# Semaphore waits on PE before the rotated retention keys are transposed into the shared `cb` PSUM banks

A Trainium2 kernel in raw Bass, reviewed for correctness before it was run.

## The reference

~~~python
import numpy as np
import jax
import jax.numpy as jnp
from jax import lax
D_MODEL = 1024
BATCH = 1
SEQ = 512
DEPTH = 1
RET_HEADS = 4
RET_QK_DIM = 128
RET_V_DIM = 256
MLSTM_HEADS = 4
MLSTM_QK_DIM = 128
MLSTM_V_DIM = 256
CONV_WIDTH = 4
CHUNK = 128
ROPE_BASE = 10000.0
N_GROUPS = 4
EXPERTS_PER_GROUP = 8
N_EXPERTS = N_GROUPS * EXPERTS_PER_GROUP
TOP_K = 2
D_EXPERT = 512
MOE_BLOCK = 128
NORM_EPS = 1e-6
RET_QK = RET_HEADS * RET_QK_DIM
RET_V = RET_HEADS * RET_V_DIM
M_QK = MLSTM_HEADS * MLSTM_QK_DIM
M_V = MLSTM_HEADS * MLSTM_V_DIM
IN_SPLITS = (RET_QK, RET_QK, RET_V, RET_V, M_QK, M_QK, M_V, M_V, MLSTM_HEADS, MLSTM_HEADS, D_MODEL, D_MODEL)
D_IN = RET_QK * 2 + RET_V * 2 + M_QK * 2 + M_V * 2 + MLSTM_HEADS * 2 + D_MODEL * 2
kernel_name = "hybrid_retention_mlstm_hmoe"
def split_points(widths):
    pts, acc = [], 0
    for w in widths[:-1]:
        acc += w
        pts.append(acc)
    return pts
def rms_norm(x, w):
    xf = x.astype(jnp.float32)
    y = xf * lax.rsqrt(jnp.mean(xf * xf, axis=-1, keepdims=True) + NORM_EPS)
    return (y * w.astype(jnp.float32)).astype(x.dtype)
def head_rms_norm(xh):
    B, S, H, d = xh.shape
    y = xh * lax.rsqrt(jnp.mean(xh * xh, axis=-1, keepdims=True) + NORM_EPS)
    return y.reshape(B, S, H * d)
def rotary(x, positions):
    d = x.shape[-1]
    inv_freq = 1.0 / (ROPE_BASE ** (jnp.arange(0, d, 2, dtype=jnp.float32) / d))
    ang = positions.astype(jnp.float32)[:, None] * inv_freq[None, :]
    cos = jnp.cos(ang)[None, :, None, :]
    sin = jnp.sin(ang)[None, :, None, :]
    x1, x2 = jnp.split(x, 2, axis=-1)
    return jnp.concatenate([x1 * cos - x2 * sin, x2 * cos + x1 * sin], axis=-1)
def to_chunks(t):
    B, S, H, d = t.shape
    return t.reshape(B, S // CHUNK, CHUNK, H, d).transpose(1, 0, 3, 2, 4)
def from_chunks(t):
    nc, B, H, L, d = t.shape
    return t.transpose(1, 0, 3, 2, 4).reshape(B, nc * L, H, d)
def retention_chunkwise(q, k, v, log_gamma):
    B, S, H, dk = q.shape
    dv = v.shape[-1]
    idx = jnp.arange(CHUNK, dtype=jnp.float32)
    rel = idx[:, None] - idx[None, :]
    causal = rel >= 0
    decay_mask = jnp.where(causal[None], jnp.exp(log_gamma[:, None, None] * jnp.where(causal, rel, 0.0)[None]), 0.0)
    q_decay = jnp.exp(log_gamma[:, None] * (idx + 1.0)[None, :])
    k_decay = jnp.exp(log_gamma[:, None] * (CHUNK - 1.0 - idx)[None, :])
    chunk_decay = jnp.exp(log_gamma * CHUNK)
    def step(R, inp):
        qi, ki, vi = inp
        s = jnp.einsum('bhld,bhmd->bhlm', qi, ki) * decay_mask[None]
        o = (jnp.einsum('bhlm,bhme->bhle', s, vi)
             + jnp.einsum('bhld,bhde->bhle', qi, R) * q_decay[None, :, :, None])
        R = (R * chunk_decay[None, :, None, None]
             + jnp.einsum('bhld,bhle->bhde', ki * k_decay[None, :, :, None], vi))
        return R, o
    R0 = jnp.zeros((B, H, dk, dv), jnp.float32)
    _, o = lax.scan(step, R0, (to_chunks(q), to_chunks(k), to_chunks(v)))
    return from_chunks(o)
def mlstm_chunkwise(q, k, v, i_pre, f_pre):
    B, S, H, dk = q.shape
    dv = v.shape[-1]
    nc = S // CHUNK
    log_f = jax.nn.log_sigmoid(f_pre)
    gate_chunks = lambda g: g.reshape(B, nc, CHUNK, H).transpose(1, 0, 3, 2)
    causal = jnp.tril(jnp.ones((CHUNK, CHUNK), dtype=bool))
    def step(carry, inp):
        C, n, m = carry
        qi, ki, vi, ii, lfi = inp
        b = jnp.cumsum(lfi, axis=-1)
        a = b + m[..., None]
        dmat = jnp.where(causal, b[..., :, None] - b[..., None, :] + ii[..., None, :], -jnp.inf)
        m_t = jnp.maximum(a, jnp.max(dmat, axis=-1))
        w_inter = jnp.exp(a - m_t)
        s = jnp.einsum('bhld,bhmd->bhlm', qi, ki) * jnp.exp(dmat - m_t[..., None])
        num = jnp.einsum('bhlm,bhme->bhle', s, vi) + jnp.einsum('bhld,bhde->bhle', qi, C) * w_inter[..., None]
        den = jnp.sum(s, axis=-1) + jnp.einsum('bhld,bhd->bhl', qi, n) * w_inter
        h = num / jnp.maximum(jnp.abs(den), jnp.exp(-m_t))[..., None]
        b_last = b[..., -1]
        g = b_last[..., None] - b + ii
        m_new = jnp.maximum(b_last + m, jnp.max(g, axis=-1))
        keep = jnp.exp(b_last + m - m_new)
        wk = ki * jnp.exp(g - m_new[..., None])[..., None]
        C = C * keep[..., None, None] + jnp.einsum('bhld,bhle->bhde', wk, vi)
        n = n * keep[..., None] + jnp.sum(wk, axis=-2)
        return (C, n, m_new), h
    carry0 = (jnp.zeros((B, H, dk, dv), jnp.float32), jnp.zeros((B, H, dk), jnp.float32),
              jnp.zeros((B, H), jnp.float32))
    _, h = lax.scan(step, carry0, (to_chunks(q), to_chunks(k), to_chunks(v), gate_chunks(i_pre), gate_chunks(log_f)))
    return from_chunks(h)
def causal_depthwise_conv(u, w, b):
    y = lax.conv_general_dilated(u, w.astype(u.dtype), window_strides=(1,), padding=[(w.shape[0] - 1, 0)],
                                 dimension_numbers=('NWC', 'WIO', 'NWC'), feature_group_count=u.shape[-1])
    return y + b.astype(u.dtype)
def hybrid_mixer(h, positions, w_in, ret_gn_w, w_ret_branch, conv_w, conv_b, b_i, b_f, mlstm_gn_w,
                 w_mlstm_branch, w_out):
    B, S, _ = h.shape
    f32 = jnp.float32
    proj = h @ w_in
    (r_q, r_k, r_v, r_g, m_q, m_k, m_v, m_o, m_i, m_f, gate_r, gate_m) = jnp.split(proj, split_points(IN_SPLITS), axis=-1)
    log_gamma = jnp.log(1.0 - 2.0 ** (-5.0 - jnp.arange(RET_HEADS, dtype=f32)))
    rq = rotary(r_q.reshape(B, S, RET_HEADS, RET_QK_DIM).astype(f32), positions)
    rk = rotary(r_k.reshape(B, S, RET_HEADS, RET_QK_DIM).astype(f32), positions) * (RET_QK_DIM ** -0.5)
    rv = r_v.reshape(B, S, RET_HEADS, RET_V_DIM).astype(f32)
    ret = head_rms_norm(retention_chunkwise(rq, rk, rv, log_gamma))
    ret = ret * ret_gn_w.astype(f32) * jax.nn.silu(r_g.astype(f32))
    y_ret = ret.astype(h.dtype) @ w_ret_branch
    qk = jax.nn.silu(causal_depthwise_conv(jnp.concatenate([m_q, m_k], axis=-1), conv_w, conv_b))
    mq, mk = jnp.split(qk, 2, axis=-1)
    mq = mq.reshape(B, S, MLSTM_HEADS, MLSTM_QK_DIM).astype(f32)
    mk = mk.reshape(B, S, MLSTM_HEADS, MLSTM_QK_DIM).astype(f32) * (MLSTM_QK_DIM ** -0.5)
    mv = m_v.reshape(B, S, MLSTM_HEADS, MLSTM_V_DIM).astype(f32)
    i_pre = m_i.astype(f32) + b_i.astype(f32)
    f_pre = m_f.astype(f32) + b_f.astype(f32)
    hm = mlstm_chunkwise(mq, mk, mv, i_pre, f_pre).reshape(B, S, M_V) * jax.nn.sigmoid(m_o.astype(f32))
    hm = head_rms_norm(hm.reshape(B, S, MLSTM_HEADS, MLSTM_V_DIM)) * mlstm_gn_w.astype(f32)
    y_m = hm.astype(h.dtype) @ w_mlstm_branch
    merged = jax.nn.sigmoid(gate_r) * y_ret + jax.nn.sigmoid(gate_m) * y_m
    return merged @ w_out
def hierarchical_moe(h, w_group, b_group, w_expert_router, b_expert_router, w_gate, w_up, w_down):
    B, S, D = h.shape
    T = B * S
    xt = h.reshape(T, D)
    xf = xt.astype(jnp.float32)
    group_prob = jax.nn.softmax(xf @ w_group.astype(jnp.float32) + b_group.astype(jnp.float32), axis=-1)
    g_w, g_idx = lax.top_k(group_prob, 1)
    e_logits = (xf @ w_expert_router.astype(jnp.float32) + b_expert_router.astype(jnp.float32)).reshape(T, N_GROUPS, EXPERTS_PER_GROUP)
    sel_logits = e_logits[jnp.arange(T), g_idx[:, 0]]
    top_logits, e_idx = lax.top_k(sel_logits, TOP_K)
    e_w = jax.nn.softmax(top_logits, axis=-1)
    weights = g_w * e_w
    expert_id = g_idx * EXPERTS_PER_GROUP + e_idx
    A = T * TOP_K
    P = A + N_EXPERTS * MOE_BLOCK
    n_blocks = P // MOE_BLOCK
    flat_e = expert_id.reshape(A).astype(jnp.int32)
    flat_tok = jnp.repeat(jnp.arange(T, dtype=jnp.int32), TOP_K)
    flat_w = weights.reshape(A)
    order = jnp.argsort(flat_e)
    se = flat_e[order]
    counts = jnp.bincount(flat_e, length=N_EXPERTS)
    padded = ((counts + MOE_BLOCK - 1) // MOE_BLOCK) * MOE_BLOCK
    start = jnp.cumsum(counts) - counts
    pend = jnp.cumsum(padded)
    pstart = pend - padded
    dest = pstart[se] + (jnp.arange(A, dtype=jnp.int32) - start[se])
    slot_tok = jnp.full((P,), T, dtype=jnp.int32).at[dest].set(flat_tok[order])
    slot_w = jnp.zeros((P,), jnp.float32).at[dest].set(flat_w[order])
    blk_start = jnp.arange(n_blocks, dtype=jnp.int32) * MOE_BLOCK
    blk_e = jnp.minimum(jnp.sum(blk_start[:, None] >= pend[None, :], axis=-1), N_EXPERTS - 1)
    x_pad = jnp.concatenate([xt, jnp.zeros((1, D), xt.dtype)], axis=0)
    xs = x_pad[slot_tok].reshape(n_blocks, MOE_BLOCK, D)
    def expert_block(args):
        xb, e = args
        return (jax.nn.silu(xb @ w_gate[e]) * (xb @ w_up[e])) @ w_down[e]
    ys = lax.map(expert_block, (xs, blk_e)).reshape(P, D)
    ys = ys * slot_w[:, None].astype(ys.dtype)
    out = jax.ops.segment_sum(ys, slot_tok, num_segments=T + 1)[:T]
    return out.reshape(B, S, D)
def setup_inputs(seed: int = 0) -> dict:
    key = jax.random.key(seed)
    ks = jax.random.split(key, 24)
    L, D = DEPTH, D_MODEL
    def nrm(k, shape, scale):
        return jax.random.normal(k, shape, jnp.float32) * scale
    return {
        "x": nrm(ks[0], (BATCH, SEQ, D), 1.0),
        "norm_mix_w": 1.0 + nrm(ks[1], (L, D), 0.02),
        "w_in": nrm(ks[2], (L, D, D_IN), D ** -0.5),
        "ret_gn_w": 1.0 + nrm(ks[3], (L, RET_V), 0.02),
        "w_ret_branch": nrm(ks[4], (L, RET_V, D), RET_V ** -0.5),
        "mlstm_conv_w": nrm(ks[5], (L, CONV_WIDTH, 1, 2 * M_QK), CONV_WIDTH ** -0.5),
        "mlstm_conv_b": nrm(ks[6], (L, 2 * M_QK), 0.01),
        "b_igate": nrm(ks[7], (L, MLSTM_HEADS), 0.1),
        "b_fgate": jnp.linspace(3.0, 6.0, MLSTM_HEADS, dtype=jnp.float32)[None, :] + nrm(ks[8], (L, MLSTM_HEADS), 0.1),
        "mlstm_gn_w": 1.0 + nrm(ks[9], (L, M_V), 0.02),
        "w_mlstm_branch": nrm(ks[10], (L, M_V, D), M_V ** -0.5),
        "w_out": nrm(ks[11], (L, D, D), D ** -0.5),
        "norm_ffn_w": 1.0 + nrm(ks[12], (L, D), 0.02),
        "w_group": nrm(ks[13], (L, D, N_GROUPS), D ** -0.5),
        "b_group": nrm(ks[14], (L, N_GROUPS), 0.01),
        "w_expert_router": nrm(ks[15], (L, D, N_EXPERTS), D ** -0.5),
        "b_expert_router": nrm(ks[16], (L, N_EXPERTS), 0.01),
        "w_gate": nrm(ks[17], (L, N_EXPERTS, D, D_EXPERT), D ** -0.5),
        "w_up": nrm(ks[18], (L, N_EXPERTS, D, D_EXPERT), D ** -0.5),
        "w_down": nrm(ks[19], (L, N_EXPERTS, D_EXPERT, D), D_EXPERT ** -0.5),
        "norm_final_w": 1.0 + nrm(ks[20], (D,), 0.02),
    }
def reference(x, norm_mix_w, w_in, ret_gn_w, w_ret_branch, mlstm_conv_w, mlstm_conv_b, b_igate, b_fgate,
              mlstm_gn_w, w_mlstm_branch, w_out, norm_ffn_w, w_group, b_group, w_expert_router,
              b_expert_router, w_gate, w_up, w_down, norm_final_w):
    positions = jnp.arange(x.shape[1], dtype=jnp.int32)
    for layer in range(DEPTH):
        h = rms_norm(x, norm_mix_w[layer])
        x = x + hybrid_mixer(h, positions, w_in[layer], ret_gn_w[layer], w_ret_branch[layer], mlstm_conv_w[layer],
                             mlstm_conv_b[layer], b_igate[layer], b_fgate[layer], mlstm_gn_w[layer],
                             w_mlstm_branch[layer], w_out[layer])
        h = rms_norm(x, norm_ffn_w[layer])
        x = x + hierarchical_moe(h, w_group[layer], b_group[layer], w_expert_router[layer], b_expert_router[layer],
                                 w_gate[layer], w_up[layer], w_down[layer])
    return rms_norm(x, norm_final_w)
_drawn_inputs = setup_inputs
def setup_inputs(seed=0):
    import zlib
    import numpy as np
    out = dict(_drawn_inputs(seed))
    spreads = {}
    factors = {'ret_gn_w': 16.858,
     'mlstm_conv_b': 4.263,
     'b_igate': 64.0,
     'mlstm_gn_w': 10.724,
     'b_group': 16.979,
     'b_expert_router': 14.912,
     'norm_final_w': 8.726,
     'norm_ffn_w': 5.019}
    for name, (base, spread) in spreads.items():
        noise = np.random.default_rng([zlib.crc32(name.encode()), seed]).standard_normal(out[name].shape)
        drawn = base * np.exp(spread * noise) if base else spread * noise
        out[name] = jnp.asarray(drawn.astype(out[name].dtype))
    for name, factor in factors.items():
        out[name] = (out[name] * factor).astype(out[name].dtype)
    return out
~~~

## The kernel before

This version failed with a data race:

~~~text
PsumBankConflict: PSUM bank conflict (core 0): PE WRITE(cb) and the earlier DVE READ(cb) both use PSUM bank 5, partitions 0-31, and nothing orders them: the earlier instruction is DVE instruction #50 and engine PE is only synchronized with DVE instructions through #47. Two engines may not access one 2048-byte PSUM bank within the same 32-partition quadrant at the same time, reads included and whether or not their bytes overlap (here partitions 0-127 on DVE and 0-127 on PE): the bank is one single-ported RAM per partition and the hardware does not arbitrate. On trn2 the NEFF runs to completion and NRT reports TRAINIUM_NC_ERROR_TYPE_PSUM_COLLISION (NRT_EXEC_COMPLETED_WITH_ERR, code 1004), a colliding read can return corrupted data and a colliding Activation or DVE write is mostly dropped; measured for every pairing of a PE write, an Activation read or write and a DVE read or write in one block, clean across quadrants and across banks. Order the two with a semaphore wait, or put them on different banks. (neuron-cc's scheduler fences such pairs, in a pass concourse does not run; Tile serializes the accesses to each PSUM bank.)
Prior Instruction I-7608 : DVE TensorTensor wait:S[rq_turned]>=2 out=[dt.float32@rqT_54_set+128:[[2048, 128], [512, 4], [1, 128]]] in=[dt.float32@cb_set+512:[[2048, 128], [1, 512]], dt.float32@kc_121_set+896:[[2031, 128], [1, 512]]] op=AluOpType.mult  update:S[rqT_ready]++1
[cut]
~~~

Parts that the change does not touch are left out, as marked.

~~~python
import concourse.bass as bass
from concourse import mybir
from contextlib import ExitStack
F32 = mybir.dt.float32
F32R = mybir.dt.float32r
F16 = mybir.dt.float16
I32 = mybir.dt.int32
ALU = mybir.AluOpType
ACT = mybir.ActivationFunctionType
AX = mybir.AxisListType
P = 128
T = 512
D = 1024
TT = T // P
KD = D // P
H = 4
DK = 128
DV = 256
DA = DV + 1
NE, NG, EG = 32, 4, 8
FE = 512
KF = FE // P
CAP = 64
ROUNDS = T // CAP
EPS = 1e-6
BIG = 1e30
NO_TOKEN = 1024
KB = 1024
C_RQ, C_RK, C_RV, C_RG = 0, 512, 1024, 2048
C_MQ, C_MK, C_MV, C_MO = 3072, 3584, 4096, 5120
C_IF, C_GR, C_GM = 6144, 6152, 7176
B_RQ, B_RK, B_RV, B_MQ, B_MK, B_MV, B_RG, B_GR, B_GM, B_MO, B_WR, B_WM, B_WO = 0, 1, 2, 4, 5, 6, 8, 10, 12, 14, 16, 18, 20
BLOCKS = 22
IN_COLS = [C_RQ, C_RK, C_RV, C_RV + 512, C_MQ, C_MK, C_MV, C_MV + 512, C_RG, C_RG + 512,
           C_GR, C_GR + 512, C_GM, C_GM + 512, C_MO, C_MO + 512]
CHANNEL_MAJOR = {B_MQ, B_MK, B_GR, B_GR + 1, B_GM, B_GM + 1, B_WR, B_WR + 1, B_WM, B_WM + 1}
MIX_PAIRS = 4 * BLOCKS
RING = 4
LEAD = RING - 1
RSTD_STEPS = 5
MIX_RAW = 3
MOE_RAW = 18
IN_FLIGHT = 4
PAIRS = NE // 2
PAIR_CHUNKS = 12
R_CHUNKS = PAIR_CHUNKS * PAIRS
LOOP_PAIRS = 2 * MOE_RAW // PAIR_CHUNKS
LAST_CHUNKS = R_CHUNKS - PAIR_CHUNKS
SP_LOOPS = (LAST_CHUNKS - MOE_RAW) // (2 * MOE_RAW)
PE_LOOPS = (PAIRS - 2) // LOOP_PAIRS
K_IDENT = 0
K_RMASK = K_IDENT + P
K_NOTYET = K_RMASK + H * P
K_BEFORE = K_NOTYET + P
K_QDEC = K_BEFORE + P
K_COS = K_QDEC + H * P
K_SIN = K_COS + TT * 64
K_KDEC = K_SIN + TT * 64
K_SLOT = K_KDEC + H
K_PRIO = K_SLOT + CAP
K_TOK = K_PRIO + NE
K_LIMIT = K_TOK + TT
K_SELH = K_LIMIT + ROUNDS - 1
K_END = K_SELH + H * P
K_ROW = K_END
K_ALL = K_ROW + T
GAMMA = [1.0 - 2.0 ** (-5.0 - h) for h in range(H)]
def hybrid_block(nc, x, norm_mix_w, w_in, ret_gn_w, w_ret, conv_w, conv_b, b_i, b_f, mlstm_gn_w, w_mlstm, w_out,
                 norm_ffn_w, w_group, b_group, w_router, b_router, w_gate, w_up, w_down, norm_final_w, consts, out):
    ctx = ExitStack()
    with ctx:
# ... lines 72 to 74 left out
        def sem(name):
            return ctx.enter_context(nc.semaphore(name))
# ... lines 77 to 175 left out
        pj = ctx.enter_context(nc.psum_tensor("pj", [P, 4, 512], F32))
        cb = ctx.enter_context(nc.psum_tensor("cb", [P, 4, 512], F32))
        x_dram = nc.dram_tensor("x_scratch", [T, D], F32).ap()
        g_dram = nc.dram_tensor("g_scratch", [1, H, T], F32).ap()
# ... lines 180 to 199 left out
        gd_out, gb_in, gmix_ok, dt_in, dt_ok, wint_ok = (sem(n) for n in (
            "G_in_dram", "G_broadcast_in", "G_by_head", "decay_exponents", "decay_ready", "inter_weight_ready"))
        rope_ok, rqT_ps, rqT_ok, rkT_ps, rkT_ok = (sem(n) for n in (
            "rotated", "rq_turned", "rqT_ready", "rk_turned", "rkT_ready"))
        r_s, r_st, r_o, r_out, r_R = (sem(n) for n in ("ret_scores", "ret_masked", "ret_products", "ret_out", "ret_state"))
# ... lines 205 to 277 left out
                        sp.dma_start(wrt[:, 4 * a:4 * a + 4, NG:36], w_router[0][rows, :].rearrange("(p k) n -> p k n", k=4)).then_inc(br_in, 16)
                        sp.dma_start(nwc[:, 4 * a:4 * a + 4], norm_ffn_w[0][rows].rearrange("(p k) -> p k", k=4)).then_inc(br_in, 16)
                    sp.dma_start(brt[:, 0:NG], b_group[0:1, :].to_broadcast([P, NG])).then_inc(br_in, 16)
                    sp.dma_start(brt[:, NG:36], b_router[0:1, :].to_broadcast([P, NE])).then_inc(br_in, 16)
                mix_chunk(n)
            def moe_chunk(m, r, i, used):
                n, kind, half, a = chunk_of(m)
                e, s = i * (2 * LOOP_PAIRS) + (2 * n + a), m % MOE_RAW
                if used:
                    if m >= IN_FLIGHT:
                        wait_chunk(sp, r, i, m - IN_FLIGHT)
                    else:
                        wait_chunk(sp, r - 1, 0, m - IN_FLIGHT + R_CHUNKS)
                    sp.sem_inc(sp_past, 1)
                    if m >= MOE_RAW:
                        wait_chunk_used(sp, r, i, m - MOE_RAW)
                    else:
                        wait_chunk_used(sp, r - 1, 0, (R_CHUNKS - 1 - s) // MOE_RAW * MOE_RAW + s)
                    sp.sem_inc(sp_past, 1)
                if kind == 2:
                    wd = w_down[0][e] if isinstance(e, int) else w_down[0][bass.ds(e, 1)].rearrange("a f d -> (a f) d")
                    sp.dma_start(raw_moe[s][:, :, :].rearrange("p (f c) n -> p f (c n)", f=2),
                                 wd.rearrange("(a p f) n -> p a f n", a=2, f=2)[:, half, :, :]).then_inc(moe_in[s], 16)
                else:
                    w = (w_gate, w_up)[kind][0]
                    wg = w[e] if isinstance(e, int) else w[bass.ds(e, 1)].rearrange("a f d -> (a f) d")
                    sp.dma_start(raw_moe[s][:, :, :],
                                 wg.rearrange("(a p k) n -> p a k n", a=2, k=4)[:, half, :, :]).then_inc(moe_in[s], 16)
            def round_chunks(r):
                if not isinstance(r, int):
                    for m in range(LAST_CHUNKS, R_CHUNKS):
                        moe_chunk(m, r - 1, 0, True)
                    for m in range(MOE_RAW):
                        moe_chunk(m, r, 0, True)
                with sp.Fori(0, SP_LOOPS, 1) as i:
                    for m in range(MOE_RAW, 3 * MOE_RAW):
                        moe_chunk(m, r, i, True)
                for m in range(MOE_RAW + SP_LOOPS * 2 * MOE_RAW, LAST_CHUNKS):
                    moe_chunk(m, r, 0, True)
            sp.wait_ge(mo_v, 8)
            moe_chunk(0, 0, 0, False)
            moe_chunk(1, 0, 0, False)
            sp.wait_ge(full[3], B_WO)
            for m in range(2, 6):
                moe_chunk(m, 0, 0, False)
            sp.wait_ge(mgl_ok, KD)
            moe_chunk(6, 0, 0, False)
            moe_chunk(7, 0, 0, False)
            for t in range(TT):
                sp.wait_ge(free[t], BLOCKS)
                sp.dma_start(x_dram[t * P:(t + 1) * P, :], x2[:, t, :]).then_inc(st_in, 16)
            for m in range(8, 16):
                moe_chunk(m, 0, 0, False)
            sp.dma_start(irow[:, :], consts[:, K_ROW:K_ALL]).then_inc(ir_in, 16)
            sp.dma_start(wfin, norm_final_w.rearrange("(a d) -> a d", a=1).to_broadcast([P, D])).then_inc(wf_in, 16)
            sp.wait_ge(lg_ps, 1)
            for m in range(16, MOE_RAW):
                moe_chunk(m, 0, 0, False)
            round_chunks(0)
            sp.wait_ge(cnt_ok, 1)
            most = sp.value_load(cnt[0:1, 0:1], min_val=0, max_val=T)
            with sp.Fori(1, ROUNDS, 1) as r:
                with sp.If(most > r * CAP):
                    round_chunks(r)
            extra = sp.value_load(cnt[0:1, 1:2], min_val=0, max_val=ROUNDS - 1)
            for m in range(LAST_CHUNKS, R_CHUNKS):
                moe_chunk(m, extra, 0, True)
            for t in range(TT):
                sp.wait_ge(fin_ok, t + 1)
                sp.dma_start(out[0][t * P:(t + 1) * P, :], x2[:, t, :]).then_inc(out_in, 16)
            sp.wait_ge(out_in, 16 * TT)
        @block.tensor
        def _(pe):
            def turn(o, i, k=P):
                return nc.tensor.transpose(o, i, kc[0:k, K_IDENT:K_IDENT + k])
            pe.wait_ge(c_in, 32)
            pe.wait_ge(v_in, 80)
            turn(cb[:, 3, 0:64], vrow[:, :], 64).then_inc(vT, 1)
            for t in range(TT):
                pe.wait_ge(xs_ok[t % 2], t // 2 + 1)
                if t == 0:
                    pe.wait_ge(vC, 1)
                for k in range(KD):
                    m = turn((pj, cb)[k // 4][:, k % 4, t * P:(t + 1) * P], xs0[:, t, k * P:(k + 1) * P])
                    if t == TT - 1:
                        m.then_inc(hT_ps, 1)
            def mix_half(b, j, half, ah, al):
                s = j % RING
                if half == 0:
                    pe.wait_ge(wl_ok, 4 * b + j + 1)
                    if b == 0:
                        pe.wait_ge(hTl_ok, 2 * j + 2)
                elif b == 0 and j == 0:
                    pe.wait_ge(hTl_ok, 4)
                for i in (2 * half, 2 * half + 1):
                    if j == 0 and b > 0:
                        pe.wait_ge(free[i], b)
                    cols = slice(i * P, (i + 1) * P)
                    for kk in range(2):
                        k = 2 * j + kk
                        if b in CHANNEL_MAJOR:
                            ops = ((wh[:, s, kk, cols], ah[:, k, :]), (wh[:, s, kk, cols], al[:, k, :]), (wl[:, s, kk, cols], ah[:, k, :]))
                        else:
                            ops = ((ah[:, k, cols], wh[:, s, kk, :]), (al[:, k, cols], wh[:, s, kk, :]), (ah[:, k, cols], wl[:, s, kk, :]))
                        for n, (lhsT, rhs) in enumerate(ops):
                            m = nc.tensor.matmul(pj[:, i, :], lhsT, rhs, start=k == 0 and n == 0, stop=k == KD - 1 and n == 2)
                    if j == 3:
                        m.then_inc(full[i], 1)
                    elif i == 3:
                        m.then_inc(pair_used, 1)
            def ret_scores(c, h):
                i, cs = 4 * c + h, slice(c * P, (c + 1) * P)
                if i == 0:
                    pe.wait_ge(rqT_ok, TT)
                    pe.wait_ge(rkT_ok, TT)
                elif i >= 2:
                    pe.wait_ge(r_out, i - 1)
                nc.tensor.matmul(cb[:, i % 2, 0:P], rkT[:, h, cs], rqT[:, h, cs], start=True, stop=True).then_inc(r_s, 1)
            def ret_products(c, h):
                i, cs, hv = 4 * c + h, slice(c * P, (c + 1) * P), slice(h * DV, (h + 1) * DV)
                pe.wait_ge(r_st, i + 1)
                m = nc.tensor.matmul(cb[:, i % 2, P:P + DV], st[:, i % 2, :], rvo[:, c, hv], start=True, stop=c == 0)
                if c > 0:
                    pe.wait_ge(r_R, i - 3)
                    m = nc.tensor.matmul(cb[:, i % 2, P:P + DV], rqT[:, h, cs], Rst[:, h, :], start=False, stop=True)
                if c < TT - 1:
                    if i >= 2:
                        pe.wait_ge(r_R, i - 1)
                    m = nc.tensor.matmul(cb[:, 2 + i % 2, 0:DV], rkn[:, c, h * P:(h + 1) * P], rvo[:, c, hv], start=True, stop=True)
                m.then_inc(r_o, 1)
            def ml_scores(c, h):
                i, cs = 4 * c + h, slice(c * P, (c + 1) * P)
                if i == 0:
                    pe.wait_ge(r_out, 16)
                    pe.wait_ge(r_R, 12)
                    pe.wait_ge(mqk_ok, 8)
                elif i >= 2:
                    pe.wait_ge(m_h, i - 1)
                    pe.wait_ge(m_C, min(i - 1, 12))
                nc.tensor.matmul(cb[:, i % 2, 0:P], mkT[:, h, cs], mqT[:, h, cs], start=True, stop=True)
                turn(cb[:, 2 + i % 2, 0:P], mkT[:, h, cs]).then_inc(m_s, 1)
            def ml_products(c, h):
                i, cs = 4 * c + h, slice(c * P, (c + 1) * P)
                pe.wait_ge(m_st, i + 1)
                m = nc.tensor.matmul(cb[:, i % 2, P:P + DA], st[:, i % 2, :], mva[:, c, h, :], start=True, stop=c == 0)
                if c > 0:
                    pe.wait_ge(m_C, i - 3)
                    pe.wait_ge(wq_ok, H)
                    m = nc.tensor.matmul(cb[:, i % 2, P:P + DA], gbc[:, h, cs], Cst[:, h, :], start=False, stop=True)
                pe.wait_ge(m_wk, i + 1)
                if c < TT - 1:
                    m = nc.tensor.matmul(cb[:, 2 + i % 2, P:P + DA], wk[:, i % 2, :], mva[:, c, h, :], start=True, stop=True)
                m.then_inc(m_o, 1)
            def turn_out(n, src):
                if n == 0:
                    pe.wait_ge(m_h, 16)
                    pe.wait_ge(ret_ok, 16)
                elif n >= 4:
                    pe.wait_ge(tr_l, n - 3)
                if n in (8, 12):
                    pe.wait_ge(hm_ok, (n - 4) // 4)
                for t in range(TT):
                    m = turn(cb[:, n % 4, t * P:(t + 1) * P], src(t, n % KD))
                m.then_inc(tr_ps, 1)
            def gate_columns(a):
                if a == 0:
                    pe.wait_ge(grow_ok, 1)
                    pe.wait_ge(rqT_ok, TT)
                for c in range(TT):
                    turn(cb[:, 3, a * 16 + c * 4:a * 16 + c * 4 + 4], grow[:, (3, 2, 4)[a], c * P:(c + 1) * P], H)
                if a == 2:
                    pe.wait_ge(gmix_ok, 1)
                    nc.tensor.matmul(cb[:, 3, 48:80], onesq[0:H, :], gmix[:, :, :, :].rearrange("k a h c -> k (a h c)"),
                                     start=True, stop=True).then_inc(gtiny, 1)
            for b in range(BLOCKS):
                act = (hTh, hTl) if b < B_WR else (retTh, retTl) if b < B_WM else (mixTh, mixTl) if b < B_WO else (mrgTh, mrgTl)
                if b == B_RK:
                    pe.wait_ge(gwl_ok, 2)
                    for k in range(KD):
                        for n, (w_, a_) in enumerate(((wgh, hTh), (wgh, hTl), (wgl, hTh))):
                            m = nc.tensor.matmul(cb[:, 3, :], w_[:, k, :], a_[:, k, :], start=k == 0 and n == 0, stop=k == KD - 1 and n == 2)
                    m.then_inc(g_ps, 1)
                if b == B_WR:
                    pe.wait_ge(tr_l, KD)
                if b == B_WM:
                    pe.wait_ge(tr_l, 2 * KD)
                for j in range(4):
                    if b == B_WO:
                        pe.wait_ge(mgl_ok, 2 * j + 2)
                    mix_half(b, j, 0, *act)
                    if B_MQ <= b < B_RG:
                        ret_scores(b - B_MQ, j)
                    if B_RG <= b < B_GM:
                        ml_scores(b - B_RG, j)
                    if b in (B_GM, B_GM + 1):
                        turn_out(4 * (b - B_GM) + j, lambda t, n: rvo[:, t, n * P:(n + 1) * P])
                    if b in (B_WR, B_WR + 1):
                        turn_out(8 + 4 * (b - B_WR) + j, lambda t, n: mva[:, t, n // 2, (n % 2) * P:(n % 2 + 1) * P])
                    if b == B_RV + 1:
                        pe.wait_ge(rope_ok, TT + j + 1)
                        if j == 0:
                            pe.wait_ge(rqT_ok, 1)
                        if j == 3:
                            pe.wait_ge(gcol_ok, 1)
                        for h in range(H):
                            m = turn(cb[:, j, h * P:(h + 1) * P], rkn[:, j, h * P:(h + 1) * P])
                        m.then_inc(rkT_ps, 1)
                        if j in (1, 2):
                            gate_columns(2 * j - 2)
                    mix_half(b, j, 1, *act)
                    if b == B_RV:
                        pe.wait_ge(rope_ok, j + 1)
                        if j == 3:
                            pe.wait_ge(grow_a, 2)
                        for h in range(H):
                            m = turn(cb[:, j, h * P:(h + 1) * P], rqn[:, j, h * P:(h + 1) * P])
                        m.then_inc(rqT_ps, 1)
                    if b == B_RV + 1 and j == 1:
                        gate_columns(1)
                    if B_MQ <= b < B_RG:
                        ret_products(b - B_MQ, j)
                    if B_RG <= b < B_GM:
                        ml_products(b - B_RG, j)
            def turn_stream(t):
                pe.wait_ge(free[t], BLOCKS)
                for half in range(2):
                    bank = cb[:, 2 * t + half, :] if t < 2 else pj[:, 2 * t + half - TT, :]
                    for k in range(4):
                        m = turn(bank[:, k * P:(k + 1) * P], x2[:, t, 512 * half + k:512 * (half + 1):4])
                    m.then_inc(h2T_ps, 1)
            def logits(t):
                pe.wait_ge(h2T_v, t + 1)
                pe.wait_ge(h2T_a, t + 1)
                for k in range(KD):
                    m = nc.tensor.matmul(cb[:, 0, t * 36:(t + 1) * 36], h2T[:, k, t * P:(t + 1) * P], wrt[:, k, :], start=k == 0, stop=k == KD - 1)
                return m
            pe.wait_ge(tr_l, 2 * KD)
            for t in range(3):
                turn_stream(t)
            pe.wait_ge(wrt_ok, 1)
            logits(0)
            turn_stream(3)
            for t in range(1, TT):
                m = logits(t)
            m.then_inc(lg_ps, 1)
            pe.wait_ge(hot_in, 1)
            for t in range(TT + 1):
                for t2 in range(min(t + 1, TT)):
                    m = nc.tensor.matmul(cb[:, 1, t * NE:(t + 1) * NE], (before16 if t2 == t else ones16)[:, :], hot16[:, t2 * NE:(t2 + 1) * NE],
                                         start=t2 == 0, stop=t2 == min(t, TT - 1))
            m.then_inc(pos_ps, 1)
            def turn_x(N, part):
                if part == 0:
                    pe.wait_ge(gat, N * 16 + 16)
                    pe.sem_inc(pe_past, 1)
                for k in range(4):
                    m = turn(cb[:, part, k * P:(k + 1) * P], xg[:, 512 * part + k:512 * (part + 1):4])
                m.then_inc(xT_ps, 1)
            def gate_or_up(r, i, n, up, half):
                N, m = r * PAIRS + i * LOOP_PAIRS + n, PAIR_CHUNKS * n + 4 * up + 2 * half
                if not up:
                    pe.wait_ge(xT_ok, N * 2 + (half + 1))
                if half == 0 and (not isinstance(N, int) or N > 0):
                    pe.wait_ge((q_ok, h_ok)[up], N)
                wait_chunk(pe, r, i, m)
                wait_chunk(pe, r, i, m + 1)
                pe.sem_inc(pe_past, 1)
                for k in range(4):
                    for a in range(2):
                        mm = nc.tensor.matmul(pj[a * CAP:(a + 1) * CAP, up, :], xT[:, 4 * half + k, a * CAP:(a + 1) * CAP],
                                              raw_moe[(m + a) % MOE_RAW][:, k, :], start=half == 0 and k == 0, stop=half == 1 and k == 3)
                        if k == 3:
                            mm.then_inc((g_f, u_f)[up] if half else first_used, 1)
            def turn_h(N):
                pe.wait_ge(h_ok, N + 1)
                for f in range(KF):
                    first = 256 * (f // 2) + f % 2
                    m = turn(cb[:, 1, f * P:(f + 1) * P], sg[:, first:first + 255:2])
                m.then_inc(ht_ps, 1)
            def down(r, i, n, half):
                N, m = r * PAIRS + i * LOOP_PAIRS + n, PAIR_CHUNKS * n + 8 + 2 * half
                if half == 0:
                    pe.wait_ge(hf_ok, N + 1)
                    if not isinstance(N, int) or N > 0:
                        pe.wait_ge(yl_ok, N * 2)
                wait_chunk(pe, r, i, m)
                wait_chunk(pe, r, i, m + 1)
                pe.sem_inc(pe_past, 1)
                for n4 in range(4):
                    f, c = (n4 // 2, n4 % 2) if half == 0 else (n4 % 2, n4 // 2)
                    for a in range(2):
                        mm = nc.tensor.matmul(pj[a * CAP:(a + 1) * CAP, 2 + c, :], hf[:, 2 * half + f, a * CAP:(a + 1) * CAP],
                                              raw_moe[(m + a) % MOE_RAW][:, 2 * f + c, :], start=half == 0 and f == 0, stop=half == 1 and f == 1)
                        if f == 1 and half == 1:
                            mm.then_inc(y_f[c], 1)
                        elif f == 1 and c == 1:
                            mm.then_inc(first_used, 1)
            def product(bank, g):
                t, c = divmod(g, 2)
                nc.tensor.matmul(bank, hot[:, t * P:(t + 1) * P], yh[:, c * 512:(c + 1) * 512], start=True, stop=False)
                return nc.tensor.matmul(bank, hot[:, t * P:(t + 1) * P], yl[:, c * 512:(c + 1) * 512], start=False, stop=True)
            def combine(N, groups):
                for g in groups:
                    if g == 0:
                        pe.wait_ge(oh_ok, N + 1)
                    if g < 2:
                        pe.wait_ge(yl_ok, N * 2 + (g + 1))
                    pe.wait_ge(c_add, N * 8 + (g + 1))
                    pe.sem_inc(pe_past, 1)
                    product(cb[:, 2 + g % 2, :], g).then_inc(c_ps, 1)
            def last_pair(r):
                n = PAIRS - 1
                N = r * PAIRS + n
                gate_or_up(r, 0, n, 0, 0)
                gate_or_up(r, 0, n, 0, 1)
                gate_or_up(r, 0, n, 1, 0)
                combine(N - 1, range(0, 2))
                gate_or_up(r, 0, n, 1, 1)
                combine(N - 1, range(2, 4))
                turn_h(N)
                combine(N - 1, range(4, 8))
                down(r, 0, n, 0)
                down(r, 0, n, 1)
            def moe_round(r):
                N0 = r * PAIRS
                if not isinstance(r, int):
                    last_pair(r - 1)
                    combine(N0 - 1, range(8))
                pe.wait_ge(hot_ok, r + 1)
                for n in range(2 * TT):
                    for a in range(2):
                        m = nc.tensor.matmul(cb[a * CAP:(a + 1) * CAP, 2, 0:PAIRS], at16[:, n // TT, n % TT, :], what[:, n // TT, n % TT, a:NE:2],
                                             start=n == 0, stop=n == 2 * TT - 1)
                        if n == 2 * TT - 1:
                            m.then_inc(tab_ps, 1)
                pe.wait_ge(at_ok, r + 1)
                pe.wait_ge(ww_ok, 1)
                for n in range(2 * TT):
                    k, t = divmod(n, TT)
                    for a in range(2):
                        m = nc.tensor.matmul(cb[a * CAP:(a + 1) * CAP, 3, 0:NE], at_slot[:, k, t, :], wrhot[:, k, :, t * NE + a:(t + 1) * NE:2],
                                             start=n == 0, stop=n == 2 * TT - 1)
                        if n == 2 * TT - 1:
                            m.then_inc(wt_ps, 1)
                turn_x(N0, 0)
                turn_x(N0, 1)
                for half in range(2):
                    gate_or_up(r, 0, 0, 0, half)
                for half in range(2):
                    gate_or_up(r, 0, 0, 1, half)
                turn_x(N0 + 1, 0)
                turn_h(N0)
                down(r, 0, 0, 0)
                turn_x(N0 + 1, 1)
                down(r, 0, 0, 1)
                def pair(i, n):
                    N = N0 + i * LOOP_PAIRS + n
                    gate_or_up(r, i, n, 0, 0)
                    gate_or_up(r, i, n, 0, 1)
                    gate_or_up(r, i, n, 1, 0)
                    combine(N - 1, range(0, 2))
                    gate_or_up(r, i, n, 1, 1)
                    turn_x(N + 1, 0)
                    turn_h(N)
                    combine(N - 1, range(2, 4))
                    down(r, i, n, 0)
                    turn_x(N + 1, 1)
                    combine(N - 1, range(4, 6))
                    down(r, i, n, 1)
                    combine(N - 1, range(6, 8))
                with pe.Fori(0, PE_LOOPS, 1) as i:
                    for n in range(1, 1 + LOOP_PAIRS):
                        pair(i, n)
                for n in range(1 + LOOP_PAIRS * PE_LOOPS, PAIRS - 1):
                    pair(0, n)
            moe_round(0)
            pe.wait_ge(cnt_ok, 1)
            most = pe.value_load(cnt[0:1, 0:1], min_val=0, max_val=T)
            with pe.Fori(1, ROUNDS, 1) as r:
                with pe.If(most > r * CAP):
                    moe_round(r)
            extra = pe.value_load(cnt[0:1, 1:2], min_val=0, max_val=ROUNDS - 1)
            last_pair(extra)
            N = extra * PAIRS + (PAIRS - 1)
            pe.wait_ge(c_add, N * 8 + 2)
            pe.wait_ge(oh_ok, N + 1)
            for g in range(8):
                if g < 2:
                    pe.wait_ge(yl_ok, N * 2 + (g + 1))
                    pe.sem_inc(pe_past, 1)
                if g >= 4:
                    pe.wait_ge(fadd, g - 3)
                product((cb[:, 2, :], cb[:, 3, :], pj[:, 0, :], pj[:, 1, :])[g % 4], g).then_inc(fc_ps, 1)
        @block.scalar
        def _(act):
            chain = [0]
            def own(ins):
                chain[0] += 1
                ins.then_inc(a_own, 1)
                act.wait_ge(a_own, chain[0])
            def mix_head(q):
                n = q // 2
# ... lines 680 to 897 left out
        def _(dve):
# ... lines 899 to 903 left out
            V = nc.vector
# ... lines 905 to 937 left out
            def rq_turned(t):
                dve.wait_ge(rqT_ps, t + 1)
                V.tensor_tensor(rqT[:, :, t * P:(t + 1) * P], cb[:, t, :].rearrange("p (h l) -> p h l", h=H),
                                kc[:, K_QDEC:K_QDEC + H * P].rearrange("p (h l) -> p h l", h=H), ALU.mult).then_inc(rqT_ok, 1)
            def ret_masked(i):
                dve.wait_ge(r_s, i + 1)
# ... lines 944 to 1387 left out
_INS = ['x', 'norm_mix_w', 'w_in', 'ret_gn_w', 'w_ret_branch', 'mlstm_conv_w', 'mlstm_conv_b', 'b_igate', 'b_fgate',
        'mlstm_gn_w', 'w_mlstm_branch', 'w_out', 'norm_ffn_w', 'w_group', 'b_group', 'w_expert_router',
        'b_expert_router', 'w_gate', 'w_up', 'w_down', 'norm_final_w']
def kernel(**inputs):
# ... lines 1392 to 1397 left out
    for name in _INS:
        a = _np.ascontiguousarray(inputs[name])
        arrays[f"in_{name}_dram"] = a
        args.append(nc.dram_tensor(f"in_{name}_dram", a.shape, _mybir.dt.from_np(a.dtype), kind="ExternalInput").ap())
    arrays["in_consts_dram"] = constants()
    args.append(nc.dram_tensor("in_consts_dram", arrays["in_consts_dram"].shape, F32, kind="ExternalInput").ap())
    args.append(nc.dram_tensor("out_0_dram", (1, T, D), F32, kind="ExternalOutput").ap())
# ... lines 1405 to 1408 left out
~~~

## The change

In block `B_RV + 1` the tensor engine transposes the rotated retention keys into the four `cb` banks that held the transposed queries one block earlier. The change makes each key tile wait until the Vector engine has evacuated the query tile of the same bank, using the count in `rqT_ok`. Waiting tile by tile lets PE start on bank 0 while later query tiles are still being read, without waiting for all four at the first tile.

~~~diff
--- before.py
+++ after.py
@@ -474,10 +474,9 @@
                     if b in (B_WR, B_WR + 1):
                         turn_out(8 + 4 * (b - B_WR) + j, lambda t, n: mva[:, t, n // 2, (n % 2) * P:(n % 2 + 1) * P])
                     if b == B_RV + 1:
                         pe.wait_ge(rope_ok, TT + j + 1)
-                        if j == 0:
-                            pe.wait_ge(rqT_ok, 1)
+                        pe.wait_ge(rqT_ok, j + 1)
                         if j == 3:
                             pe.wait_ge(gcol_ok, 1)
                         for h in range(H):
                             m = turn(cb[:, j, h * P:(h + 1) * P], rkn[:, j, h * P:(h + 1) * P])
~~~

## The check

The check is the build for the chip, then a run in the instruction-level simulator with its race detector on. The run must end, and the outputs must be finite and agree with the reference within bounds. The ways it can end:

A. it passes
B. a data race: two accesses to the same memory (SBUF, PSUM or DRAM) that nothing orders, a PSUM bank conflict among them
C. a semaphore race: a wait that different increments can meet, or an increment or clear that is not ordered with a wait and can change what the wait sees
D. deadlock or hang: instructions wait on each other for ever, whether the build finds the cycle, the simulator stops, or the run times out
E. NaN or inf turns up in an output or on the way
F. wrong values: finite, but they differ from the reference by more than the check allows
G. a read of memory that was never written or still holds another tile's data, or an access out of bounds
H. the build refuses the kernel: no space, an operand or instruction that the hardware rules do not allow, or a check of the builder such as low-precision accumulation
I. the chip stops the program with an error

## The review, before the run

**The reported conflict.** The reader is `rq_turned` with `wait:S[rq_turned]>=2`, so t = 1, reading `cb[:, 1, :]`. `pj` takes banks 0-3 and `cb` takes 4-7, so this is PSUM bank 5. The PE writer is the key transpose `turn(cb[:, j, h * P:(h + 1) * P], rkn...)` at j = 1. The old code waited for `rqT_ok` only at j = 0 and only to 1. By the Trainium skill's PSUM page, two engines on one bank and quadrant collide unless something orders them.

**New counts, tile by tile.** `rq_turned(t)` increments `rqT_ok` once, on the instruction that reads bank t. The shown increments come from one in-order engine.
- j = 0: wait 1, bank 0 read by t = 0. Unchanged.
- j = 1: wait 2, so t = 1 has completed its read of bank 1. This closes the reported pair.
- j = 2: wait 3. It is already implied by `pe.wait_ge(rqT_ok, TT)` in `gate_columns(0)`, which runs at j = 1.
- j = 3: wait 4, implied likewise. `gcol_ok` also guards the gate columns held in bank 3.

**Deadlock from the stronger wait.** Only j = 1 is really new. `rq_turned(1)` needs `rqT_ps` at 2, given by PE in block `B_RV`. The failing run had already recorded DVE #50 when PE reached the j = 1 key transpose, so #50 does not depend on that transpose or on anything later on PE. The wait can therefore be met. A few instructions later, `gate_columns(0)` already demanded a count of 4. That wait lies past the old failure and has not been exercised. It hangs only if DVE places `rq_turned(2)` or `rq_turned(3)` behind work that needs the second half of pair 13. The DVE order is not shown, but the `rqT_ps` counts they need come from block `B_RV`, which is finished by then.

**Bank 3 (PSUM bank 7).** The gate product is read before `grow_a` reaches 2, and the query transpose waits for that. `gate_columns(0)` waits for `rq_turned(3)`. The column groups 0:16, 16:32, 32:48 and 48:80 are disjoint, and `gtiny` fires on the last write. The key transpose waits for `gcol_ok`. This is safe if `gcol_ok` covers every reader.

**Later users of `cb`.**
- `ret_scores` at i = 0 waits for `rqT_ok` and `rkT_ok` at 4, covering all four banks. From i = 2, `r_out >= i - 1` covers product i - 2 in the same bank.
- `ret_products` waits for `r_st >= i + 1` before writing the bank that the mask step reads. It waits for `r_R >= i - 1` before reusing bank 2 + i % 2, and `r_R >= i - 3` matches the state of index i - 4.
- `ml_scores` starts after `r_out` 16 and `r_R` 12. Its cap `min(i - 1, 12)` is sound, because the last four heads write no state product and `m_wk` was already waited for.
- `turn_out` waits for `m_h` 16, then `tr_l >= n - 3` over a four-bank rotation.

**pj and the weight ring.** Untouched by the change. `free[i] >= b` guards the product banks, and the weight ring keeps its existing waits.

**Semaphore races.** `rqT_ok` only rises, and the added waits are at intermediate counts from a single producer in program order. No clear of it is shown.

**Shapes, dtypes, numerics, uninitialised reads.** No operand or address changes. The edit adds waits only, so neither values nor allocation move. `rkn` is still guarded by `rope_ok >= TT + j + 1`.

**Least trusted place.** Everything after block `B_RV + 1`, j = 1, was not reached in the failing run. That includes the gate columns, the later evacuation code on ACT and DVE that is left out, and the MoE rounds. Another unordered pair there would now be the first failure. In the visible PE code each bank reuse has a matching wait.

Chances: A 71%, B 14%, C 3%, D 4%, E 1%, F 4%, G 1%, H 1%, I 1%.

Forecast: A

## The result

The version passed the check. It also gave the right result on a Trainium2 chip.

## Why

**The earlier failure.** The reader in the message is `rq_turned` for t = 1. It waits for `S[rq_turned]>=2`, and its input starts at `cb_set+512`, which is `cb[:, 1, :]`, PSUM bank 5. In code order, the next PE write to that bank is the key transpose in block `B_RV + 1` at j = 1: `turn(cb[:, j, h * P:(h + 1) * P], rkn[:, j, h * P:(h + 1) * P])`. The part of the message shown does not print the PE instruction, so this pairing comes from counting through the code.

Before the change, the waits for `rqT_ok` around the key transposes reached these counts:

- j = 0 waited for 1, which covers the read of bank 4.
- j = 1 added nothing, so the read of bank 5 stayed open.
- j = 2 and j = 3 came after `gate_columns(0)`, which PE runs at j = 1 after that tile's transposes. It contains `pe.wait_ge(rqT_ok, TT)`, a count of 4, so banks 6 and 7 were covered.

One bank out of four was exposed, and it is the one the detector named. `pe.wait_ge(rope_ok, TT + j + 1)` did not help. The message says PE was synchronized with DVE only through #47, and the reader is #50.

**Why the new wait closes it.** The line is now `pe.wait_ge(rqT_ok, j + 1)`. `rq_turned(t)` puts its increment on the instruction that reads bank t, and the message shows that update as `S[rqT_ready]++1`. If DVE makes these calls in the order of t, a count of 2 means that the read of `cb[:, 1, :]` has completed. The calls are left out; the pass with the race detector on bears this order out. The Trainium skill's PSUM page says a semaphore increment attached to an engine instruction fires on its completion. At j = 2 and j = 3 the waits are redundant.

**Why it does not hang.** PE code order at j = 1 is the new wait for 2, four transposes, the `rkT_ps` increment, then the wait for 4 in `gate_columns(0)`. The new wait could block for ever only if `rq_turned(1)` needed something PE issues after it. In the failing run `rq_turned(1)` had already been recorded when PE made the conflicting write, so it needs nothing later. The old wait for 4 lay beyond the point of failure, and the passing run settles that it can be met.

**The neighbouring uses of bank 7.** The query transpose at j = 3 of block `B_RV` waits for `grow_a` to reach 2. The gate columns wait for all four query reads. The key transpose at j = 3 waits for `gcol_ok`. `ret_scores` starts after `rqT_ok` and `rkT_ok` both reach `TT`. The DVE and ACT sides of the gate columns are left out, so their order is known only through the pass.

**Small slips that would break it (not run).** Writing `j` for `j + 1` would make j = 1 wait for 1 and leave bank 5 as exposed as before. Moving the wait below the transposes would have the same effect.

**What the evidence does not settle.** The earlier version stopped at the conflict, so its values were never compared with the reference. The pass shows that the outputs agree within the bounds for these inputs, but not which of its many waits are strictly necessary. Whether the rounds under `with pe.If(most > r * CAP):` ran with these inputs is not shown.

## On a chip

A simulator pass covers the path these inputs take; rounds behind `If(most > r * CAP)` that were not entered stay open, which rests on the code. For this version a Trainium2 run also gave the right result, but nothing shown measures how much time the extra waits cost there.

## The review in hindsight

The forecast of A was right. The deciding step was to count `rqT_ok` tile by tile and see that "Only j = 1 is really new", because `gate_columns(0)` already forced a count of 4 before j = 2 and j = 3. This accounts for the detector naming bank 5 and shows that the edit covers the whole gap.

The second sound step was on deadlock: the review used the failing run itself, where DVE #50 had been recorded before the conflicting write, to show that the new wait can be met.

One statement was too narrow. The review said the wait for 4 hangs only if DVE places the later query reads "behind work that needs the second half of pair 13". Anything PE issues after that wait would do, the gate columns themselves included. The passing run closes this either way.

## What to carry to other kernels

When a PSUM bank is written again by PE, check for each bank that PE has waited on an increment that covers each instruction that reads it. A wait on the readiness of the next operand, such as `rope_ok` here, need not reach that reader. When a loop guards only its first trip, count what each later trip inherits from other waits, since one bank may be left open while the others are covered by chance. Before strengthening a wait, confirm that its producer needs nothing the waiter issues afterwards.
